# A change to a kernel

A Trainium2 kernel in raw Bass. Each change is traced through the code before it is run; then its result is given, and at the end why.

## The inputs

From the reference program:

~~~python
D_MODEL = 1024
BATCH = 1
SEQ = 256
DEPTH = 2
CHUNK = 64
HEAD_DIM = 64
ROT_DIM = HEAD_DIM // 4
ROPE_THETA = 500000.0
N_HEADS_A = 6
N_HEADS_B = 5
N_HEADS_C = 5
WIDTH_A = N_HEADS_A * HEAD_DIM
WIDTH_B = N_HEADS_B * HEAD_DIM
WIDTH_C = N_HEADS_C * HEAD_DIM
MIX_WIDTH = WIDTH_A + WIDTH_B + WIDTH_C
IDX_HEADS = 8
IDX_DIM = 64
TOPK_MAX = 256
PREV_CHUNKS = 8
BAND = (PREV_CHUNKS + 1) * CHUNK
REL_CLIP = 128
Q_BLOCK = 128
N_BRANCH = 3
FFN_HIDDEN = -(-8 * D_MODEL // (3 * 256)) * 256
RMS_EPS = 1e-6
FORGET_BIAS_LO = 2.0
FORGET_BIAS_HI = 6.0
SPLIT_SIZES = (WIDTH_A, WIDTH_A, WIDTH_A, IDX_HEADS * IDX_DIM, IDX_DIM, IDX_HEADS,
               3 * WIDTH_B, 3 * WIDTH_C, N_HEADS_C, N_BRANCH * D_MODEL)
IN_WIDTH = sum(SPLIT_SIZES)
N_MIXERS = 2
MOBA_HEADS = 16
MOBA_BLOCK = 256
MOBA_TOPK = 3
MOBA_Q_CHUNK = 32
DIL_GROUPS = ((128, 1), (512, 4), (2048, 16))
DIL_HEADS_PER_GROUP = 4
DIL_HEADS = DIL_HEADS_PER_GROUP * len(DIL_GROUPS)
DIL_BLOCK = 128
def setup_inputs(seed=0):
    out = dict(first_inputs(seed))
    for name, value in second_inputs(seed + 1).items():
        if name != "x":
            out[name + "_2"] = value
    return out
def setup_inputs(seed=0):
    import zlib
    import numpy as np
    out = dict(_drawn_inputs(seed))
    spreads = {}
    factors = {'ada_b': 3.32, 'norm1_g': 3.155}
    for name, (base, spread) in spreads.items():
        noise = np.random.default_rng([zlib.crc32(name.encode()), seed]).standard_normal(out[name].shape)
        drawn = base * np.exp(spread * noise) if base else spread * noise
        out[name] = __import__('jax').numpy.asarray(drawn.astype(out[name].dtype))
    for name, factor in factors.items():
        out[name] = (out[name] * factor).astype(out[name].dtype)
    return out
~~~

## The kernel

This version passes the check below. Parts that the changes do not touch are left out, as marked.

~~~python
from contextlib import ExitStack
import numpy as np
import concourse.bass as bass
from concourse import mybir
F32 = mybir.dt.float32
F32R = mybir.dt.float32r
I32 = mybir.dt.int32
ALU = mybir.AluOpType
ACT = mybir.ActivationFunctionType
AX_X = mybir.AxisListType.X
P = 128
S = 256
NT = S // P
D = 1024
KT = D // P
CW = 512
DEPTH = 2
DH = 64
CHUNK = 64
HA, HB, HC, HI = 6, 5, 5, 8
# ... lines 21 to 34 left out
KI = QI + HI * DH
WI = KI + DH
QB = WI + HI
# ... lines 38 to 40 left out
FC = VC + HC * DH
GATE = FC + HC
PROJ_W = GATE + 1
# ... lines 44 to 73 left out
def constants():
# ... lines 75 to 91 left out
    at, cols = {}, 0
    for name, a in parts:
        at[name] = (cols, cols + a.shape[1])
        cols += a.shape[1]
# ... lines 96 to 98 left out
        self.sem, self.name, self.known, self.new = sem, name, book[0], book[1]
        self.count = 0
    def mark(self, event):
        self.count += 1
        self.new[self.name, event] = self.count
        return 1
    def at(self, event):
        return self.known[self.name, event] if self.known else 1
def plan():
# ... lines 108 to 133 left out
    def ada(l, c):
        units = []
        for i in range(KT // UNIT_K):
# ... lines 137 to 153 left out
    def phase(parts, adas, summed=True, lead=0, tail=0):
        units = [(l, c, n) for l, c in adas for n in range(KT // UNIT_K)]
# ... lines 156 to 158 left out
        for vec_args, args in parts:
            done = []
            c = tile_chunk(*args) if args[0][0] == "fft" else chunk(*args)
            for n, u in enumerate(c["units"]):
# ... lines 163 to 166 left out
                while sent * total < (seen - lead) * len(units) and sent < len(units):
# ... lines 168 to 170 left out
                    last_ = i == KT // UNIT_K - 1
# ... lines 172 to 183 left out
    for l in range(DEPTH):
        parts = []
        for j in range(N_PROJ):
            n = min(PW, PROJ_W - j * PW)
            parts.append(((("b_in", l, j), ("b_in", l), j * PW, n), (("proj", l, j), ("w_in", l), 0, KT, j * PW, n)))
# ... lines 189 to 199 left out
        for j in range(N_GATE):
            parts.append(((("b_gate", l, j), ("b_in", l), GATE + j * CW), (("gate", l, j), ("w_in", l), 0, KT, GATE + j * CW, CW)))
# ... lines 202 to 206 left out
        for cc in range(D // CW):
            put(chunk(("wout", l, cc), ("w_out", l), 0, KT, cc * CW, CW))
# ... lines 209 to 213 left out
        parts.append((None, (("ffg", l, 0), ("w_ffn_in", l), 0, KT, 0, CW)))
        parts.append((None, (("ffu", l, 0), ("w_ffn_in", l), 0, KT, FFN, CW)))
# ... lines 216 to 225 left out
    for i in range(2):
        heads = (MOBA_H, DIL_H)[i]
        w = 3 * heads * DH
        for j in range(-(-w // CW)):
            n = min(CW, w - j * CW)
            put(chunk(("qkv", i, j), (("moba_w_qkv", "dil_w_qkv")[i],), 0, KT, j * CW, n))
# ... lines 232 to 234 left out
        put(chunk(("mi", i, 0), ("mlp_w_in", i), 0, KT, 0, CW))
# ... lines 236 to 242 left out
    for kind in ("ada", "w"):
        for n, u in enumerate(u for u in stream if u["kind"] == kind):
            u["index"] = n
    last = {}
    for c in chunks:
        place = c["pair"] if c["kind"] == "gemm" else ("ada", c["bank"])
        c["before"] = last.get(place)
        last[place] = c["key"]
    return chunks, stream
def heads_one():
    out = [dict(kind="I", h=h, q=QI + h * DH, k=KI) for h in range(HI)]
    out += [dict(kind="B", h=h, q=QB + h * DH, k=KB + h * DH, v=VB + h * DH, o=(HA + h) * DH) for h in range(HB)]
    out += [dict(kind="C", h=h, q=QC + h * DH, k=KC + h * DH, v=VC + h * DH, o=(HA + HB + h) * DH) for h in range(HC)]
# ... lines 256 to 259 left out
    kind = "MD"[i]
# ... lines 261 to 264 left out
def program(nc, ctx, dram, out, cat, book):
# ... lines 266 to 295 left out
    X, _ = place("x_rows", [P, NT, D])
    O, _ = place("o_rows", [P, NT, D])
    HT, turned_at = place("turned", [P, KT, 2, S], F32R)
    SUM_LO, _ = place("sum_low", [P, CW], F32R)
    ONES_R, _ = place("ones_rounded", [P, P], F32R)
    ONES = ONES_R[:, :].bitcast(F32)
    RAW, _ = place("raw_units", [P, NR, UNIT_K, CW])
    HI_, _ = place("hi_units", [P, NH, UNIT_K, CW], F32R)
    LO, _ = place("lo_units", [P, NH, UNIT_K, CW], F32R)
    VEC, _ = place("row_vectors", [P, NV, CW])
    PROJ, union = place("proj_rows", [P, NT, PROJ_W])
    GATES, gates_at = place("gate_rows", [P, NT, 3 * D])
    ADA_G, _ = place("ada_units", [P, NG, UNIT_K, CW], at=gates_at)
    ADA_P, _ = place("ada_units_3", [P, NPR, UNIT_K, CW], at=union)
    assert NPR * UNIT_K * CW <= NT * PROJ_W
    AT, _ = place("turned_wide", [P, DFF // P, 2, S], F32R, at=union)
    TG, _ = place("ffn_tanh", [P, 2, NT, CW], at=union + FFN // P * 2 * S * 4)
    RT, _ = place("mlp_relu", [P, 2, NT, CW], at=union + DFF // P * 2 * S * 4)
# ... lines 314 to 317 left out
    SUM_HI, _ = place("mod_rounded", [P, 6 * D], F32R, at=mod_at)
    ADA_U, _ = place("ada_units_4", [P, NU, UNIT_K, CW], at=mod_at + 6 * CW * 4)
    FIRST, _ = place("first_biases", [P, 4 * CW], at=turned_at + 4 * 2 * S * 4)
    free_at = [mod_at]
    def in_mod(name, shape):
        t, at = place(name, shape, at=free_at[0])
        free_at[0] = at + -(-int(np.prod(shape[1:])) * 4 // 32) * 32
        assert free_at[0] <= mod_at + 2 * D * 4
        return t
    QKT = in_mod("qk_turned", [P, 2, 2 * S])
    KIT = in_mod("idx_keys_turned", [P, S])
    IDX = in_mod("idx_scores", [P, 3 * P])
    KEY2 = IDX[:, 0:NT * P].rearrange("p (t n) -> p t n", t=NT)
    QKV, _ = place("qkv_rows", [P, NT, 3 * D], at=union)
    RTMP, _ = place("rotary_tmp", [P, 2, CW], at=union + DFF // P * 2 * S * 4)
    QKV_END = union + NT * 3 * D * 4
    QKT2, _ = place("qk_turned_2", [P, 3, 2 * S], at=QKV_END)
    PT2, _ = place("probs_turned_2", [P, 3, 3 * P], at=QKV_END + 3 * 2 * S * 4)
    plan_at[0] = -(-max(top) // 64) * 64
    SM, _ = place("scores", [P, 3, 3 * P])
    PT, pt_at = place("probs_turned", [P, 2, 3 * P])
    MB, mb_at = place("bias_masks", [P, HB, S])
    CM, cm_at = place("forget_masks", [P, HC, 3 * P])
    BT, _ = place("branch_turned", [P, 6, 2, S], F32R, at=mb_at)
    assert mb_at + 6 * 2 * S * 4 <= cm_at + HC * 3 * P * 4
    ADA_M, _ = place("ada_units_2", [P, NC, UNIT_K, CW], at=pt_at)
    assert pt_at + NC * UNIT_K * CW * 4 <= cm_at + HC * 3 * P * 4
    n_early, n_const = cat["inv"][1], cat["dil0"][0]
    CON, _ = place("constants", [P, n_const])
    DILM, _ = place("dilated_masks", [P, 3, S], at=cm_at)
    SMALL, _ = place("small", [P, 420])
    SQ = SM[:, :, :].rearrange("p a b -> p (a b)")[:, 0:NT * CW].rearrange("p (t n) -> p t n", t=NT)
    POS, _ = place("positions_int", [P, NT], I32)
    RB, _ = place("rel_rows", [DEPTH * HB, 2 * REL + 1], at=cm_at)
    RE, _ = place("rel_extended", [DEPTH * HB, 3 * P], at=cm_at + 2048)
    assert max(top) <= nc.sbuf_usable_end, (max(top), nc.sbuf_usable_end)
    scratch = nc.dram_tensor("rel_scratch", [DEPTH * HB, 3 * P], F32)
    def con(name):
        a, b = cat[name]
        return CON[:, a:b]
    used = [0]
    def small(n):
        used[0] += n
        assert used[0] <= 420
        return SMALL[:, used[0] - n:used[0]]
# ... lines 363 to 376 stand in the diff
    EARLY = DIL_H - 3
    def tp_user_before(pipe, h):
        return max((g for g in range(h) if pipe["tp"][g] == pipe["tp"][h]), default=-1)
    def score_bank(pipe, h):
        return BANK[pipe["sb"][h // 2 % len(pipe["sb"])][h % 2]]
    N_SM = 3
    N_HEADS = HI + HB + HC + HA
    LAST_OF_TURN = (HI + HB + HC - 1,) * 3 + (N_HEADS - 3, N_HEADS - 1)
    def sem(name):
        return ctx.enter_context(nc.semaphore(name))
    def signal(name):
        return Signal(sem(name), name, book)
    raw_in = [sem(f"raw_in{i}") for i in range(NR)]
    ada_in = {"gates": [sem(f"ada_in{i}") for i in range(NG)], "masks": [sem(f"ada_in_2_{i}") for i in range(NC)],
              "rows": [sem(f"ada_in_3_{i}") for i in range(NPR)], "upper": [sem(f"ada_in_4_{i}") for i in range(NU)],
              "mod": [sem("ada_in_5")]}
    vec_in = [sem(f"vec_in{i}") for i in range(NV)]
    x_in, c_in, pos_in, const_in, rel_in = (sem(n) for n in ("x_in", "c_in", "pos_in", "const_in", "rel_in"))
    late_const_in, first_bias_in = sem("late_const_in"), sem("first_bias_in")
    scratch_in, dil_in, out_in = sem("scratch_in"), sem("dil_in"), sem("out_in")
    bias_in = [sem(f"bias_in{h}") for h in range(HB)]
    hi_ready = signal("hi_ready")
    lo_ready = signal("lo_ready")
    unit_used = signal("unit_used")
    ada_used = signal("ada_used")
    ada_pooled = signal("ada_pooled")
    ada_multiplied = signal("ada_multiplied")
    vec_used = signal("vec_used")
    product = signal("product")
    drained = signal("drained")
    turned = signal("turned")
    turned_hi = signal("turned_hi")
    turned_lo = signal("turned_lo")
    rows = signal("rows")
    act_side = signal("act_side")
    qk_in_psum = signal("qk_in_psum")
    qk_turned = signal("qk_turned")
    scored = signal("scored")
    masked = signal("masked")
    exped = signal("exped")
    p_in_psum = signal("p_in_psum")
    p_turned = signal("p_turned")
    p_turned_act = signal("p_turned_act")
    headed = signal("headed")
# ... lines 421 to 425 left out
    chain = signal("chain")
# ... lines 427 to 460 left out
    def _(sp):
        sp.dma_start(COND, dram["c"].rearrange("b (p k) -> (b p) k", p=P)).then_inc(c_in, 16)
        sp.dma_start(CON[:, 0:n_early], dram["constants"][:, 0:n_early]).then_inc(const_in, 16)
        for item in stream:
# ... lines 465 to 491 left out
            else:
# ... lines 493 to 500 left out
                if key == dil_at:
                    sp.wait_ge(masked.sem, masked.at((DEPTH - 1, HI + HB + HC - 1)))
# ... lines 503 to 513 left out
    def _(pool):
        def gain_rows(half):
            pool.wait_ge(x_in, 16)
            g = vec_ready(pool, ("norm1_g", 0, half))
            cols = slice(half * CW, (half + 1) * CW)
            for t in range(NT):
                ins = pool.tensor_tensor(O[:, t, cols], X[:, t, cols], g, ALU.mult)
# ... lines 521 to 555 left out
    def _(pe):
# ... lines 557 to 571 left out
                pe.wait_ge(drained.sem, drained.at(c["before"]))
        def unit(c, i, A, tiles=range(NT)):
            u = c["units"][i]
            if i == 0 and tiles[0] == 0 and c["before"] is not None:
# ... lines 576 to 604 left out
                pe.wait_ge(drained.sem, drained.at(c["before"]))
            elif i == 0:
                pair_free(c)
        def turned_unit(c, i, A):
# ... lines 609 to 613 left out
            for kt in range(KT):
# ... lines 615 to 622 left out
                ins = pe.matmul(bank[:, 0:S], LO[:, s, b, at:at + P], A[:, kt, 0, :], start=False, stop=kt == KT - 1)
# ... lines 624 to 643 left out
        def turn_tile(tag, src, n, ready):
# ... lines 645 to 649 left out
            for j in range(4):
                ins = pe.transpose(BANK[(TQ, TP)[n % 2]][:, j * P:(j + 1) * P],
# ... lines 652 to 664 left out
        def ada_sum(c):
# ... lines 666 to 668 left out
            by = ada_done_by(c["units"][-1])
            pe.wait_ge(by.sem, by.at(c["units"][-1]["index"]))
# ... lines 671 to 685 left out
        def turn(tag, src, groups, n, ready, ntiles=KT):
# ... lines 687 to 691 left out
            for t in range(NT):
                for j in range(min(2, ntiles - 2 * g)):
                    ins = pe.transpose(BANK[(TQ, TP)[n % 2]][:, (j * NT + t) * P:(j * NT + t + 1) * P],
# ... lines 695 to 698 left out
                ada_sum(todo.pop(0))
        def turn_and_start(tag, src, ready, A, ntiles=KT, turned_before=0, between=None):
            n_groups = -(-ntiles // 2)
            c = todo.pop(0)
            for n in range(n_groups + 1):
                if between and n == 2:
                    ada_sum(between)
                if turned_before <= n < n_groups:
                    turn(tag, src, range(n_groups), n, ready, ntiles)
                if n:
                    pe.wait_ge(turned_lo.sem, turned_lo.at((tag, n - 1)))
                    unit(c, n - 1, A)
        def wide(tag, following):
            c = todo.pop(0)
            for i in range(len(c["units"])):
                pe.wait_ge(turned_lo.sem, turned_lo.at((tag, 0, 1) if i < CW // P // 2 else (tag, "tile", 2 * i + 1)))
                unit(c, i, AT)
            sums()
            ending(AT, following)
        def attention(tag, heads, src, weave, pipe):
            real = lambda h: 0 <= h < len(heads) and heads[h]["kind"] != "I"
            def weigh_head(h):
                if real(h):
                    bank = BANK[pipe["tp"][h]]
                    copied = p_turned_act if pipe["act_copies"] and h % 2 else p_turned
                    pe.wait_ge(copied.sem, copied.at((tag, h)))
                    v = heads[h]["v"]
                    pt = pipe["pt"][:, h % pipe["n_pt"], :]
                    pe.matmul(bank[:, 384:448], pt[:, 0:P], src[:, 0, v:v + DH], start=True, stop=True)
                    pe.matmul(bank[:, 448:512], pt[:, P:2 * P], src[:, 0, v:v + DH], start=True, stop=False)
                    pe.matmul(bank[:, 448:512], pt[:, 2 * P:3 * P], src[:, 1, v:v + DH], start=False, stop=True)\
                        .then_inc(headed.sem, headed.mark((tag, h)))
            def turn_head(h):
                if real(h):
                    pe.wait_ge(exped.sem, exped.at((tag, h)))
                    if real(tp_user_before(pipe, h)):
                        pe.wait_ge(head_out.sem, head_out.at((tag, tp_user_before(pipe, h))))
                    bank = BANK[pipe["tp"][h]]
                    for at, cols in ((0, slice(S, S + P)), (P, slice(0, P)), (2 * P, slice(P, S))):
                        ins = pe.transpose(bank[:, at:at + P], SM[:, h % N_SM, cols], con("ident"))
                    ins.then_inc(p_in_psum.sem, p_in_psum.mark((tag, h)))
            for k in range(len(heads) + pipe["weigh"]):
                h = k - pipe["score"]
                if 0 <= h < len(heads) and h % 2 == 0:
# ... lines 743 to 750 stand in the diff
                        pe.wait_ge(drained.sem, drained.at(("ada", tag, (7, 9)[tag])))
                    slot = h // 2 % pipe["n_qk"]
                    kk = KIT[:, :] if heads[h]["kind"] == "I" else pipe["qk"][:, slot, S:2 * S]
                    for n in range(2):
                        rows_ = slice(n * DH, (n + 1) * DH)
                        pe.matmul(score_bank(pipe, h + n)[:, 0:S], pipe["qk"][rows_, slot, P:S], kk[rows_, :], start=True, stop=True)
                    for n in range(2):
                        rows_ = slice(n * DH, (n + 1) * DH)
                        pe.matmul(score_bank(pipe, h + n)[:, S:S + P], pipe["qk"][rows_, slot, 0:P], kk[rows_, 0:P], start=True, stop=True)\
                            .then_inc(scored.sem, scored.mark((tag, h + n)))
                if k < len(heads) and k % 2 == 0:
                    one, two = heads[k], heads[k + 1]
                    assert one["kind"] == "I" or two["k"] - one["k"] == two["q"] - one["q"] == DH
                    if k >= 2:
                        pe.wait_ge(qk_turned.sem, qk_turned.at((tag, k // 2 - 1)))
                    if one["kind"] == "A" and k - 1 in BRANCH_TURNS:
                        pe.wait_ge(turned_lo.sem, turned_lo.at((("o", tag), BRANCH_TURNS[k - 1])))
                    with_k = one["kind"] != "I" or one["h"] == 0
                    if one["kind"] == "I" and one["h"] == 0:
                        pe.wait_ge(act_side.sem, act_side.at(("keys", tag)))
                    for what, at in (("q", 0), ("k", S))[:2 if with_k else 1]:
                        for t in range(NT):
                            cols = KEY2[:, t, :] if one[what] == two[what] else src[:, t, one[what]:one[what] + 2 * DH]
                            ins = pe.transpose(BANK[TQ][:, at + t * P:at + (t + 1) * P], cols, con("ident"))
                    ins.then_inc(qk_in_psum.sem, qk_in_psum.mark((tag, k // 2)))
                if pipe["turn"] == pipe["weigh"]:
                    turn_head(k - pipe["turn"])
                    weave(k)
                    weigh_head(k - pipe["weigh"])
                else:
                    weigh_head(k - pipe["weigh"])
                    weave(k)
                    turn_head(k - pipe["turn"])
        def x_rows(i):
            def ready(t, half):
                if t == 0:
                    return rows, ("h", "final" if i == 0 else ("end2", 0), 0, half)
                return vec_used, ("final_g", half) if i == 0 else ("ln_mlp_b", 0, half)
            return ready
        pe.wait_ge(const_in, 16)
        pe.wait_ge(rows.sem, rows.at("ones"))
        def shift_sum(half, bank):
            for j in range(4):
                ins = pe.matmul(bank[:, 4 * half + j:4 * half + j + 1], MOD[:, half * CW + j * P:half * CW + (j + 1) * P], ONES[:, :][:, 0:1],
# ... lines 795 to 797 left out
        def second_scale(c, bank):
            pe.matmul(bank[:, :], ONES[:, :][0:64, :], FIRST[0:64, 3 * CW:4 * CW], start=True, stop=False)
            for u in c["units"]:
                pe.wait_ge(ada_in[u["home"]][u["slot"]], 16 * (u["turn"] + 1))
                for k in range(UNIT_K):
                    kt = u["i"] * UNIT_K + k
                    ins = pe.matmul(bank[:, :], COND[:, kt:kt + 1].to_broadcast([P, P]), ada_raw(u)[:, k, :], start=False, stop=kt == KT - 1)
# ... lines 805 to 821 left out
        for l in range(DEPTH):
# ... lines 823 to 852 left out
            def weave(k, l=l):
                if 3 <= k < 3 + HC + 1:
# ... lines 855 to 873 left out
            def forget_products(l, c):
                if c == 0:
                    pe.wait_ge(rows.sem, rows.at(("logf", l)))
                    pe.wait_ge(late_const_in, 16)
                    lf = LF.rearrange("p (t h) -> p t h", t=NT)
                    pe.matmul(BANK[TP][:, 0:HC], con("tri")[:, P:2 * P], lf[:, 0, :], start=True, stop=True)
                    pe.matmul(BANK[TP][:, HC:2 * HC], con("tri")[:, S:3 * P], lf[:, 0, :], start=True, stop=False)
                    pe.matmul(BANK[TP][:, HC:2 * HC], con("tri")[:, P:S], lf[:, 1, :], start=False, stop=True)\
                        .then_inc(forget.sem, forget.mark((l, "cols")))
                    return
                pe.wait_ge(rows.sem, rows.at(("forget cols", l) if c == 1 else ("forget mask", l, c - 2)))
                pe.matmul(BANK[TP][:, 0:S], LF[:, c - 1:c].to_broadcast([P, P]), con("tri")[:, P:3 * P], start=True, stop=False)
                pe.matmul(BANK[TP][:, 0:S], LF[:, HC + c - 1:HC + c].to_broadcast([P, P]), con("tri")[:, 0:S], start=False, stop=True)\
                    .then_inc(forget.sem, forget.mark((l, c - 1)))
            attention(l, heads, PROJ, weave, ONE)
# ... lines 889 to 910 left out
            first_turn = lambda l=l: turn_ffn(pe, turned, turned_lo, rows, drained, ("a", l), 0, CW // P, BANK, TQ, TP, O, con)
# ... lines 912 to 915 left out
        for i in range(2):
# ... lines 917 to 930 left out
            first_turn = lambda i=i: turn_ffn(pe, turned, turned_lo, rows, drained, ("a2", i), 0, CW // P, BANK, TQ, TP, O, con)
# ... lines 932 to 963 left out
    def _(act):
# ... lines 965 to 978 left out
        def turn_hi(tag, A, ntiles=KT, order=None, part=slice(None)):
            for m, g in list(enumerate(order or range(-(-ntiles // 2))))[part]:
                n = min(2, ntiles - 2 * g)
                act.wait_ge(turned.sem, turned.at((tag, g)))
                act.activation(A[:, 2 * g:2 * g + n, 0, :], BANK[(TQ, TP)[m % 2]][:, 0:n * S].rearrange("p (k s) -> p k s", k=n),
                               ACT.Copy).then_inc(turned_hi.sem, turned_hi.mark((tag, g)))
        def first_hi(half):
            act.wait_ge(rows.sem, rows.at(("shift", half)))
            for g in (2 * half, 2 * half + 1):
                act.wait_ge(turned.sem, turned.at((("n1", 0), g)))
                for k in (2 * g, 2 * g + 1):
                    ins = act.activation(HT[:, k, 0, :], BANK[(TQ, TP)[g % 2]][:, k % 2 * S:(k % 2 + 1) * S], ACT.Identity,
                                         bias=SHIFT[:, k:k + 1])
                ins.then_inc(turned_hi.sem, turned_hi.mark((("n1", 0), g)))
        def turn_hi_ffn(tag, j, n):
            for t in range(NT):
                act.wait_ge(turned.sem, turned.at((tag, j, t)))
                act.activation(AT[:, 4 * j:4 * j + n, 0, t * P:(t + 1) * P], BANK[(TQ, TP)[t]][:, 0:n * P].rearrange("p (k s) -> p k s", k=n),
# ... lines 997 to 1000 left out
        def turn_hi_tile(tag, A, n):
            t, half = n // 2, n % 2
            act.wait_ge(turned.sem, turned.at((tag, "tile", n)))
            act.activation(A[:, 4 * half:4 * half + 4, 0, t * P:(t + 1) * P],
                           BANK[(TQ, TP)[n % 2]][:, :].rearrange("p (k s) -> p k s", k=4), ACT.Copy)\
# ... lines 1006 to 1016 left out
            act.activation(NMR[:, 0:1], con("eps")[:, 0:1], ACT.Sqrt).then_inc(act_chain.sem, act_chain.mark(("table", tag)))
        def root(tag, dst, src, eps, scale):
            act.wait_ge(rows.sem, rows.at(("var", tag)))
            act.activation(dst, src, ACT.Sqrt, scale=scale, bias=con("eps")[:, eps:eps + 1])\
                .then_inc(act_side.sem, act_side.mark(("root", tag)))
        def across_norm(key, tag, rms, next_tag):
            m = min(SPLIT, len(by_key[key]["units"]))
            upto = last_unit[key] + 1 + NH - m
            prep(upto)
            bring_root_table(tag)
            for t in range(NT):
                if rms:
                    squares(tag, 1, (rows, ("x", key, t)), (t,), pair_banks(key) if tag == "final" else None)
                    root((tag, t), RSTD[:, t:t + 1], STAT[:, t:t + 1], 0, 1.0 / D)
                else:
                    root((tag, t), RSTD[:, t:t + 1], MV[:, 2 * t + 1:2 * t + 2], 1, 1.0)
                for half in range(2):
                    prep(upto + min(m, 2 * t + half + 1))
                    if next_tag is not None:
                        turn_hi_tile(next_tag, HT, 2 * t + half)
        def heads_hi(l, n):
            act.wait_ge(turned.sem, turned.at((("o", l), n)))
            for (A, k, nk, lo, hi), at in turned_parts(n):
                ins = act.activation(A[lo:hi, k:k + nk, 0, :], BANK[TQ][lo:hi, at * S:(at + nk) * S].rearrange("p (k s) -> p k s", k=nk), ACT.Copy)
            ins.then_inc(turned_hi.sem, turned_hi.mark((("o", l), n)))
        def attention(tag, heads, weave, pipe):
            for k in range(len(heads) + (pipe["turn"] if pipe["act_copies"] or heads[0]["kind"] == "I" else pipe["score"])):
                weave(k)
                if k < len(heads) and k % 2 == 0:
                    hd, p = heads[k], k // 2
                    bank = BANK[TQ]
                    slot = pipe["qk"][:, p % pipe["n_qk"], :]
                    act.wait_ge(qk_in_psum.sem, qk_in_psum.at((tag, p)))
                    if p >= pipe["n_qk"]:
                        act.wait_ge(scored.sem, scored.at((tag, 2 * (p - pipe["n_qk"]) + 1)))
                    if hd["kind"] == "I":
                        if hd["h"] == 0:
                            act.activation(KIT[:, :], bank[:, S:2 * S], ACT.Copy)\
                                .then_inc(act_chain.sem, act_chain.mark(("kit", tag)))
                        act.activation(slot[:, 0:S], bank[:, 0:S], ACT.Copy)\
                            .then_inc(qk_turned.sem, qk_turned.mark((tag, p)))
                    else:
                        act.activation(slot, bank[:, :], ACT.Copy)\
                            .then_inc(qk_turned.sem, qk_turned.mark((tag, p)))
# ... lines 1061 to 1070 stand in the diff
                    act.activation(SM[:, h % N_SM, S:S + P], SM[:, h % N_SM, S:S + P], ACT.Exp, bias=NM[:, m:m + 1], scale=-1.0,
                                   accum_out=RS[:, m:m + 1])
                    act.activation(SM[:, h % N_SM, 0:S], SM[:, h % N_SM, 0:S], ACT.Exp, bias=NM[:, m + 1:m + 2], scale=-1.0,
                                   accum_out=RS[:, m + 1:m + 2]).then_inc(exped.sem, exped.mark((tag, h)))
                h = k - pipe["turn"]
                if pipe["act_copies"] and h >= 0 and h % 2:
                    act.wait_ge(p_in_psum.sem, p_in_psum.at((tag, h)))
                    if h >= pipe["n_pt"]:
                        act.wait_ge(headed.sem, headed.at((tag, h - pipe["n_pt"])))
                    act.activation(pipe["pt"][:, h % pipe["n_pt"], :], BANK[pipe["tp"][h]][:, 0:3 * P], ACT.Copy)\
                        .then_inc(p_turned_act.sem, p_turned_act.mark((tag, h)))
                if heads[0]["kind"] == "I" and k in BRANCH_TURNS:
                    heads_hi(tag, BRANCH_TURNS[k])
        def bias_rows(l):
            for h in range(HB):
                rel = bass.AP(scratch, (l * HB + h) * 3 * P, [[1, P], [1, S]])
                act.dma_start(MB[:, h, :], rel).then_inc(bias_in[h], 16)
        act.dma_start(RB[:, :], dram["rel_bias"].rearrange("l h r -> (l h) r")).then_inc(rel_in, 16)
        act.dma_start(POS[:, :], dram["positions"].rearrange("b (t p) -> (b p) t", p=P),
                      allow_slow_non_contiguous=True).then_inc(pos_in, 16)
        act.wait_ge(c_in, 16)
        act.activation(CT, COND, ACT.Tanh, scale=0.5).then_inc(act_side.sem, act_side.mark("cond"))
        act.wait_ge(cleared.sem, cleared.at("ones"))
        act.wait_ge(rows.sem, rows.at("cleared"))
        act.dma_start(FIRST[0:1, :], dram["ada_b"][0:1, 0:4 * CW]).then_inc(first_bias_in, 16)
        act.wait_ge(const_in, 16)
        bring_root_table(("n1", 0))
        act.wait_ge(x_in, 16)
        for half in range(2):
            squares(("n1", 0), half, (act_side, "cond"))
        root(("n1", 0), RSTD, STAT[:, 0:NT], 0, 1.0 / D)
        for what, dst in (("sin", SIN), ("cos", COS)):
            act.wait_ge(rows.sem, rows.at(what))
            act.activation(dst, dst, ACT.Sin).then_inc(act_side.sem, act_side.mark(what))
        act.wait_ge(rows.sem, rows.at("rel"))
        act.dma_start(scratch[:, :], RE[:, :]).then_inc(scratch_in, 16)
        prep(2)
        for l in range(DEPTH):
            if l == 0:
                first_hi(0)
                prep(NH)
                first_hi(1)
                prep(NH + 3)
                act.wait_ge(scratch_in, 16)
                bias_rows(0)
            for j in range(N_PROJ):
                prep_chunk(("proj", l, j))
                if j == 3:
                    prep_chunk(("proj", l, j), NH + 2)
                    act.wait_ge(rows.sem, rows.at(("keys", l)))
                    wi = PROJ[:, :, WI:WI + HI]
                    act.activation(wi, wi, ACT.Copy, scale=float(np.float32(HI ** -0.5 * DH ** -0.5)))
                    act.activation(KEY2.rearrange("p t (two d) -> p t two d", two=2),
                                   PROJ[:, :, KI:KI + DH].unsqueeze(2).to_broadcast([P, NT, 2, DH]), ACT.Copy)\
# ... lines 1125 to 1133 left out
            def weave(k, l=l):
                if k == 1:
                    act.wait_ge(rows.sem, rows.at(("nabs", l)))
                    act.activation(ZE, ZA, ACT.Exp).then_inc(act_side.sem, act_side.mark(("ze", l)))
                if k == 2:
                    act.wait_ge(rows.sem, rows.at(("zu", l)))
                    act.activation(ZL, ZU, ACT.Ln).then_inc(act_side.sem, act_side.mark(("zl", l)))
# ... lines 1141 to 1163 left out
            for n in range(CW // P, FFN // P):
# ... lines 1165 to 1167 left out
                gate, up = (tile_product(act, ("fft", l, n), 0), pair_banks(("fft", l, n))[1]) if l == 0 else (BANK[TQ], BANK[TP])
# ... lines 1169 to 1178 left out
        for i in range(2):
# ... lines 1180 to 1182 left out
            def weave(k, i=i):
                if i and k == DIL_H + TWO[1]["score"]:
# ... lines 1185 to 1193 left out
            for t in range(NT):
                ins = act.activation(RT[:, 0, t, :], banks[t][:, :], ACT.Relu)
            ins.then_inc(act_side.sem, act_side.mark(("relu", i, 0)))
            for n in range(CW // P, DFF // P, 2):
# ... lines 1198 to 1200 left out
                for m in (n, n + 1):
                    act.wait_ge(rows.sem, rows.at(("sum", i, m)))
                    act.activation(RTN[:, m % 4, :], BANK[(TQ, TP)[m % 2]][:, 0:S], ACT.Relu).then_inc(act_side.sem, act_side.mark(("relu tile", i, m)))
                    prep_chunk(("mit", i, n), NH - 1 if m == n else NH)
                    hidden_hi(("a2", i), m, BANK[(TQ, TP)[m % 2]][:, 0:S])
# ... lines 1206 to 1208 left out
    def _(dve):
# ... lines 1210 to 1234 left out
        def ada_upto(n):
            while ada_done[0] < len(ada_units) and ada_units[ada_done[0]][0] < n:
# ... lines 1237 to 1241 left out
                cols = slice(u["c"] * CW, (u["c"] + 1) * CW)
# ... lines 1243 to 1245 left out
                for k in range(UNIT_K):
                    kt = u["i"] * UNIT_K + k
                    if kt == 0 and (u["l"], u["c"]) == (0, 1):
                        dve.wait_ge(cleared.sem, cleared.at("ones"))
                        dve.wait_ge(first_bias_in, 16)
                        link(v.scalar_tensor_tensor(partial, raw[:, k, :], COND[:, kt:kt + 1], FIRST[:, cols], ALU.mult, ALU.add))
# ... lines 1252 to 1255 left out
                    total = MOD[:, cols] if kt == KT - 1 and not in_two(u["l"], u["c"]) else partial
# ... lines 1257 to 1259 left out
                if u["i"] == KT // UNIT_K - 1 and in_two(u["l"], u["c"]):
                    link(ins)
                    link(v.tensor_copy(SUM_HI[:, cols], partial))
# ... lines 1263 to 1265 left out
                    ins = v.tensor_tensor(SUM_LO[:, :], partial, SUM_HI[:, cols].bitcast(F32), ALU.subtract)
                tell(ins, ada_used, u["index"])
        def ada_drain(key):
            _, l, c = key
            cols = slice(c * CW, (c + 1) * CW)
# ... lines 1271 to 1274 left out
            if name is None:
                tell(v.tensor_tensor(MOD[:, cols], bank[:, :], b, ALU.add), drained, key)
# ... lines 1277 to 1279 left out
            tell(v.scalar_tensor_tensor(MOD[:, cols], bank[:, :], 1.0, g, ALU.add, ALU.mult), drained, key)
# ... lines 1281 to 1292 left out
        def turn_lo(tag, A, ntiles=KT, order=None, part=slice(None)):
            for m, g in list(enumerate(order or range(-(-ntiles // 2))))[part]:
                n = min(2, ntiles - 2 * g)
                dve.wait_ge(turned_hi.sem, turned_hi.at((tag, g)))
                tell(v.tensor_tensor(A[:, 2 * g:2 * g + n, 1, :], BANK[(TQ, TP)[m % 2]][:, 0:n * S].rearrange("p (k s) -> p k s", k=n),
                                A[:, 2 * g:2 * g + n, 0, :].bitcast(F32), ALU.subtract),
                    turned_lo, (tag, g))
        def turn_lo_ffn(tag, j, n):
            for t in range(NT):
                dve.wait_ge(turned_hi.sem, turned_hi.at((tag, j, t)))
                tell(v.tensor_tensor(AT[:, 4 * j:4 * j + n, 1, t * P:(t + 1) * P], BANK[(TQ, TP)[t]][:, 0:n * P].rearrange("p (k s) -> p k s", k=n),
# ... lines 1304 to 1310 left out
        def turn_lo_tile(tag, A, n):
# ... lines 1312 to 1314 left out
            tell(v.tensor_tensor(part[:, :, 1, :], BANK[(TQ, TP)[n % 2]][:, :].rearrange("p (k s) -> p k s", k=4),
                                 part[:, :, 0, :].bitcast(F32), ALU.subtract), turned_lo, (tag, "tile", n))
        def scaled(half, coef, tiles=range(NT), to=None):
            for t in tiles:
                cols = slice(half * CW, (half + 1) * CW)
                ins = v.tensor_tensor(to[t][:, :] if to else O[:, t, cols], X[:, t, cols], MOD[:, coef + half * CW:coef + (half + 1) * CW], ALU.mult)
# ... lines 1321 to 1327 left out
        def first_rows(half):
            cols = slice(half * CW, (half + 1) * CW)
# ... lines 1330 to 1332 left out
            for t in range(NT):
                ins = v.scalar_tensor_tensor(O[:, t, cols], bank[:, :], RR[:, t:t + 1], O[:, t, cols], ALU.mult, ALU.mult)
            say(ins, ("h", ("n1", 0), half))
            ada_drained.append(scale)
        def first_shift(half):
            shift = ("ada", 0, half)
            bank = product_ready(dve, shift)[0]
            say(v.tensor_copy(SHIFT[:, 4 * half:4 * half + 4], bank[:, 4 * half:4 * half + 4]), ("shift", half))
            ada_drained.append(shift)
        def first_lo(half):
            for g in (2 * half, 2 * half + 1):
                dve.wait_ge(turned_hi.sem, turned_hi.at((("n1", 0), g)))
                for k in (2 * g, 2 * g + 1):
                    ins = v.scalar_tensor_tensor(HT[:, k, 1, :], BANK[(TQ, TP)[g % 2]][:, k % 2 * S:(k % 2 + 1) * S], SHIFT[:, k:k + 1],
# ... lines 1347 to 1365 left out
        def across_rms(key, gain, factor, tag, coef, shift, next_tag):
# ... lines 1367 to 1373 left out
            def norm(t):
# ... lines 1375 to 1383 left out
                        tell(ins, drained, key)
                    else:
                        link(ins)
                if t == 0:
                    dve.wait_ge(act_side.sem, act_side.at(("squares", tag, 0)))
                    add_squares()
                reciprocal_root(tag, t)
                for half, bank in ((0, first), (1, second)):
                    cols = slice(half * CW, (half + 1) * CW)
                    if coef is not None:
                        say(v.scalar_tensor_tensor(O[:, t, cols], bank[:, :], RR[:, t:t + 1],
                                                   MOD[:, shift + half * CW:shift + (half + 1) * CW], ALU.mult, ALU.add),
                            ("h", tag, t, half))
                        continue
                    g = vec_ready(dve, ("final_g", half))
                    ins = v.scalar_tensor_tensor(X[:, t, cols], bank[:, :], RR[:, t:t + 1], g, ALU.mult, ALU.mult)
                    if t:
                        vec_free(("final_g", half), ins)
                    else:
                        say(ins, ("h", tag, t, half))
            across_norm(take, norm, next_tag)
        def vec_free(name, ins):
            tell(ins, vec_used, name)
        def attention(tag, heads, mask_of, weave, pipe, outputs, late=None):
            real = lambda h: 0 <= h < len(heads) and heads[h]["kind"] != "I"
            def put_out(h):
                if real(h):
                    outputs(h, heads[h], BANK[pipe["tp"][h]])
            def copy_turned(h):
                if real(h) and not (pipe["act_copies"] and h % 2):
                    dve.wait_ge(p_in_psum.sem, p_in_psum.at((tag, h)))
                    if real(h - pipe["n_pt"]):
                        dve.wait_ge(headed.sem, headed.at((tag, h - pipe["n_pt"])))
                    tell(v.tensor_copy(pipe["pt"][:, h % pipe["n_pt"], :], BANK[pipe["tp"][h]][:, 0:3 * P]), p_turned, (tag, h))
            for k in range(len(heads) + pipe["weigh"]):
                weave(k)
                h = k - pipe["score"]
                if 0 <= h < len(heads):
                    hd = heads[h]
                    if hd["kind"] == "I":
                        dve.wait_ge(act_side.sem, act_side.at(("keys", tag)))
                        dve.wait_ge(exped.sem, exped.at((tag, h)))
                        for t, cols in ((1, slice(0, S)), (0, slice(S, S + P))):
                            acc = IDX[:, cols]
                            if h == 0:
# ... lines 1429 to 1435 stand in the diff
                        if h >= N_SM and heads[h - N_SM]["kind"] != "I":
                            dve.wait_ge(p_in_psum.sem, p_in_psum.at((tag, h - N_SM)))
                        m1, m0 = mask_of(hd)
                        m = 2 * h
                        bank = score_bank(pipe, h)
                        v.tensor_tensor_reduce(SM[:, h % N_SM, S:S + P], bank[:, S:S + P], m0, -SCALE, -PICKED, ALU.add, ALU.min, NM[:, m:m + 1])
                        tell(v.tensor_tensor_reduce(SM[:, h % N_SM, 0:S], bank[:, 0:S], m1, -SCALE, -PICKED, ALU.add, ALU.min, NM[:, m + 1:m + 2]),
                             masked, (tag, h))
                if pipe["turn"] == pipe["weigh"]:
                    copy_turned(k - pipe["turn"])
                    late(k)
                    put_out(k - pipe["weigh"])
                else:
                    put_out(k - pipe["weigh"])
                    copy_turned(k - pipe["turn"])
                    late(k)
        def scaled_output(tag):
            def put(h, hd, bank):
                m = 2 * h
                if h % 2 == 0:
                    dve.wait_ge(exped.sem, exped.at((tag, h + 1)))
                    link(v.reciprocal(RR[:, m:m + 4], RS[:, m:m + 4]))
                dve.wait_ge(headed.sem, headed.at((tag, h)))
                tell(v.tensor_tensor(O[:, :, hd["o"]:hd["o"] + DH], bank[:, 384:512].rearrange("p (t d) -> p t d", t=NT),
                                RR[:, m:m + 2].unsqueeze(2).to_broadcast([P, NT, DH]), ALU.mult),
                    head_out, (tag, h))
            return put
        link(v.memset(FIRST[0:32, CW:4 * CW], 0.0))
        say(v.memset(FIRST[64:128, CW:4 * CW], 0.0), "cleared")
        dve.wait_ge(c_in, 16)
        dve.wait_ge(act_side.sem, act_side.at("cond"))
        link(v.scalar_tensor_tensor(COND, CT, 1.0, COND, ALU.add, ALU.mult))
        say(v.tensor_scalar(COND, COND, 0.5, None, ALU.mult), "cond")
        dve.wait_ge(const_in, 16)
        say(v.tensor_scalar(ONES_R[:, :], con("ident"), 0.0, 1.0, ALU.mult, ALU.add), "ones")
        def tables():
            dve.wait_ge(rel_in, 16)
            link(v.tensor_copy(RE[:, 0:S], RB[:, 1:S + 1]))
            say(v.tensor_copy(RE[:, S:3 * P], RB[:, 2 * REL:2 * REL + 1].to_broadcast([DEPTH * HB, P])), "rel")
        def angles():
            dve.wait_ge(pos_in, 16)
            dve.wait_ge(const_in, 16)
            link(v.tensor_copy(POSF, POS[:, :]))
            for t in range(NT):
                link(v.tensor_scalar(ANG[:, 8 * t:8 * t + 8], con("inv"), POSF[:, t:t + 1], None, ALU.mult))
# ... lines 1481 to 1504 left out
        for l in range(DEPTH):
# ... lines 1506 to 1512 left out
            tmp = SM[:, :, :].rearrange("p a b -> p (a b)")
            def tables_to_psum():
                v.tensor_copy(BANK[TP][:, 0:NT * 8], COS)
                link(v.tensor_copy(BANK[TP][:, NT * 8:2 * NT * 8], SIN))
            def rope(col, n, l, event=None):
                for t in range(NT):
                    hv = PROJ[:, t, col:col + n * DH].rearrange("p (h d) -> p h d", d=DH)
                    x1, x2 = hv[:, :, 0:8], hv[:, :, 8:16]
                    cs, sn = (BANK[TP][:, at + 8 * t:at + 8 * t + 8].unsqueeze(1).to_broadcast([P, n, 8]) for at in (0, NT * 8))
                    a, c = (BANK[TP][:, at:at + 8 * n].rearrange("p (h d) -> p h d", d=8) for at in (P, 2 * P))
# ... lines 1523 to 1533 left out
            for j in range(N_PROJ):
# ... lines 1535 to 1539 left out
                for t in range(NT):
                    for at, to, m in proj_pieces(j):
                        ins = v.tensor_tensor(PROJ[:, t, to:to + m], banks[t][:, at:at + m], b[:, at:at + m], ALU.add)
# ... lines 1543 to 1553 left out
            z = PROJ[:, :, FC:FC + HC]
            as2 = lambda a: a.rearrange("p (t h) -> p t h", t=NT)
            link(v.tensor_scalar(as2(ZN), z, -1.0, None, ALU.mult))
            say(v.tensor_tensor(as2(ZA), as2(ZN), z, ALU.min), ("nabs", l))
            def log_forget(step, l=l):
                if step == 0:
                    dve.wait_ge(act_side.sem, act_side.at(("ze", l)))
                    say(v.tensor_scalar(ZU, ZE, 1.0, None, ALU.add), ("zu", l))
                    link(v.scalar_tensor_tensor(ZD, ZU, -1.0, ZE, ALU.add, ALU.subtract))
                    link(v.reciprocal(ZA, ZU))
                    link(v.tensor_tensor(ZD, ZD, ZA, ALU.mult))
                else:
                    dve.wait_ge(act_side.sem, act_side.at(("zl", l)))
                    link(v.tensor_tensor(ZL, ZL, ZD, ALU.subtract))
                    say(v.scalar_tensor_tensor(LF, ZN, 0.0, ZL, ALU.max, ALU.add), ("logf", l))
# ... lines 1569 to 1581 left out
            def weave(k, l=l):
# ... lines 1583 to 1586 left out
                if k == 3:
                    dve.wait_ge(forget.sem, forget.at((l, "cols")))
                    say(v.tensor_copy(F8, BANK[TP][:, 0:2 * HC]), ("forget cols", l))
                elif 4 <= k < 4 + HC:
                    c = k - 4
                    dve.wait_ge(forget.sem, forget.at((l, c)))
                    v.scalar_tensor_tensor(CM[:, c, 0:S], BANK[TP][:, 0:S], F8[:, HC + c:HC + c + 1], con("causal"), ALU.subtract, ALU.add)
                    say(v.scalar_tensor_tensor(CM[:, c, S:S + P], BANK[TP][:, 0:P], F8[:, c:c + 1], con("causal")[:, P:S], ALU.subtract, ALU.add),
# ... lines 1595 to 1599 left out
            def late(k, l=l):
                if k == HI + HB + HC + ONE["score"]:
# ... lines 1602 to 1612 left out
                if 0 <= r < TOPK // 8:
                    for a, cols in ((0, slice(0, S)), (8, slice(S, S + P))):
                        ins = v.max(MAX8[:, a:a + 8], IDX[:, cols])
                    link(ins)
                    for a, cols in ((0, slice(0, S)), (8, slice(S, S + P))):
                        ins = v.match_replace(IDX[:, cols], MAX8[:, a:a + 8], IDX[:, cols], PICKED)
# ... lines 1619 to 1679 left out
            for n in range(CW // P, FFN // P):
                key = ("fft", l, n)
                g, u = (bank[:, 0:S] for bank in (pair_banks(key) if l == 0 else (BANK[TQ], BANK[TP])))
# ... lines 1683 to 1699 left out
            hidden_lo(("a", l), FFN // P - 1, pair_banks(("fft", l, FFN // P - 1))[1][:, 0:S] if l == 0 else BANK[TP][:, 0:S])
# ... lines 1701 to 1742 left out
        for i in range(2):
# ... lines 1744 to 1771 left out
            else:
# ... lines 1773 to 1784 left out
                def group_weights(k):
                    if k == DIL_H + TWO[1]["score"] - 1:
# ... lines 1787 to 1791 left out
                    if k == DIL_H + TWO[1]["score"]:
                        dve.wait_ge(exped.sem, exped.at((("two", 1), DIL_H - 1)))
# ... lines 1794 to 1801 left out
                        for t in range(NT):
                            ot = O[:, t, 0:EARLY * DH].rearrange("p (h d) -> p h d", d=DH)
                            by = ww.rearrange("p (h t) -> p h t", t=NT)[:, 0:EARLY, t:t + 1].to_broadcast([P, EARLY, DH])
                            say(v.tensor_tensor(ot, ot, by, ALU.mult), "weighted" if t == NT - 1 else "weighting")
# ... lines 1806 to 1814 left out
            for n in range(CW // P, DFF // P, 2):
                key = ("mit", i, n)
                for m in (n, n + 1):
                    h = BANK[(TQ, TP)[m % 2]][:, 0:S]
# ... lines 1819 to 1821 left out
                    if m > CW // P:
                        hidden_lo(("a2", i), m - 1, BANK[(TQ, TP)[(m - 1) % 2]][:, 0:S])
                    dve.wait_ge(act_side.sem, act_side.at(("relu tile", i, m)))
                    say(v.tensor_tensor(h, RTN[:, m % 4, :], h, ALU.mult), (("a2", i), "hidden", m))
            hidden_lo(("a2", i), DFF // P - 1, BANK[TP][:, 0:S])
            residual(("mo", i, 0))
            across_ln(("mo", i, 1), ("end2", i), ("ln_mlp_g", "ln_mlp_b", i), ("x", 1) if i == 0 else None)
def turn_ffn(pe, turned, turned_lo, rows, drained, tag, j, n, BANK, TQ, TP, O, con):
    signal_, event = (drained, ("ffu", tag[1], j)) if tag[0] == "a" else (rows, (*tag, j))
    pe.wait_ge(signal_.sem, signal_.at(event))
    for t in range(NT):
        if j:
            pe.wait_ge(turned_lo.sem, turned_lo.at((tag, j - 1, t)))
        for k in range(n):
            ins = pe.transpose(BANK[(TQ, TP)[t]][:, k * P:(k + 1) * P],
# ... lines 1837 to 1839 left out
    chunks, _ = plan()
# ... lines 1841 to 1853 left out
def in_tiles(inputs):
    out = {}
    for name, to in (("w_ffn_in", "w_ffn_tiles"), ("mlp_w_in_2", "mlp_w_tiles_2")):
        w = np.asarray(inputs[name])
        tiles = w.reshape(w.shape[0], KT, P, -1, P).transpose(0, 3, 2, 1, 4)
# ... lines 1859 to 1871 left out
~~~

## The check

Each version is built for the chip and then run in the instruction-level simulator with its race detector on. The run must end, and the outputs must be finite and agree with the reference within bounds. A version can fail by a data race, a semaphore race, a deadlock, NaN or inf, wrong values, a read of memory that it has not written, or a refusal by the build. The simulator fills memory that was never written with NaN and refuses most reads of bytes that still belong to an earlier tile.

## Change 1, to the kernel above

~~~diff
--- before.py
+++ after.py
@@ -363,14 +363,15 @@
     COND, CT = small(KT), small(KT)
     POSF, ANG, KR, RED, COS, SIN = (small(NT), *(small(NT * 8) for _ in range(5)))
     MAX8 = small(16)
-    ZN, ZA, ZE, ZU, ZL, ZD, LF, F8 = (small(NT * HC) for _ in range(8))
+    FIRST_SHIFT, ZA, ZE, ZL, LF, F8 = (small(NT * HC) for _ in range(6))
     MX, NM, RS, RR = (small(48) for _ in range(4))
     STAT = small(24)
-    SHIFT = ZN[:, 0:KT]
+    SHIFT = FIRST_SHIFT[:, 0:KT]
     MV, RSTD, NMR = small(4), small(2), small(2)
     BANK = [ctx.enter_context(nc.psum_tensor(f"bank{i}", [P, CW], F32)) for i in range(8)]
     SB_ = (4, 5)
     TQ, TP = 6, 7
+    ZN, ZU, ZD = (BANK[TP][:, 3 * P + n * NT * HC:3 * P + (n + 1) * NT * HC] for n in range(3))
     ONE = dict(score=1, turn=3, weigh=3, qk=QKT, pt=PT, n_pt=2, n_qk=2, sb=(SB_,), tp=(TP,) * (HI + HB + HC + HA - 2) + SB_, act_copies=False)
     TWO = [dict(score=3, turn=5, weigh=7, qk=QKT2, pt=PT2, n_pt=3, n_qk=3, sb=(SB_, (0, 2)), tp=tp, act_copies=True)
            for tp in ([(TP, 3, 1)[h % 3] for h in range(MOBA_H)], [(TP, 3, 1)[h % 3] for h in range(DIL_H - 2)] + [*SB_])]
@@ -743,8 +744,7 @@
                     pe.wait_ge(qk_turned.sem, qk_turned.at((tag, h // 2)))
                     last = h + 1 - 2 * len(pipe["sb"])
                     if last >= 0:
-                        by = exped if heads[last]["kind"] == "I" else masked
-                        pe.wait_ge(by.sem, by.at((tag, last)))
+                        pe.wait_ge(masked.sem, masked.at((tag, last)))
                     if h == 2 and heads[0]["kind"] != "I":
                         pe.wait_ge(drained.sem, drained.at(("qkv", tag[1], -(-3 * len(heads) * DH // CW) - 1)))
                     if h == 0 and heads[0]["kind"] == "I":
@@ -1061,10 +1061,8 @@
                 h = k - pipe["score"]
                 if 0 <= h < len(heads) and heads[h]["kind"] == "I":
                     act.wait_ge(scored.sem, scored.at((tag, h)))
-                    if h >= N_SM:
-                        act.wait_ge(masked.sem, masked.at((tag, h - N_SM)))
-                    act.activation(SM[:, h % N_SM, :], score_bank(pipe, h)[:, 0:3 * P], ACT.Relu)\
-                        .then_inc(exped.sem, exped.mark((tag, h)))
+                    score = score_bank(pipe, h)[:, 0:3 * P]
+                    act.activation(score, score, ACT.Relu).then_inc(exped.sem, exped.mark((tag, h)))
                 elif 0 <= h < len(heads):
                     act.wait_ge(masked.sem, masked.at((tag, h)))
                     m = 2 * h
@@ -1429,7 +1427,7 @@
                                 prev = con("band")[:, 0:S] if t else con("band")[:, P:S]
                             else:
                                 prev = acc
-                            ins = v.scalar_tensor_tensor(acc, SM[:, h % N_SM, cols], PROJ[:, t, WI + h:WI + h + 1], prev, ALU.mult, ALU.add)
+                            ins = v.scalar_tensor_tensor(acc, score_bank(pipe, h)[:, cols], PROJ[:, t, WI + h:WI + h + 1], prev, ALU.mult, ALU.add)
                         tell(ins, masked, (tag, h))
                     else:
                         dve.wait_ge(scored.sem, scored.at((tag, h)))
~~~

### Trace

1. Diff, in order.
 a. Small buffers: `ZN, ZU, ZD` leave `SMALL`, `FIRST_SHIFT` enters it, and `SHIFT` aliases `FIRST_SHIFT`.
 b. `ZN, ZU, ZD` become slices of `BANK[TP]` (bank 7), starting at column 384.
 c. PE, before the score matmuls: the wait is always on `masked`, where it was `exped` for index heads.
 d. ACT, index heads: relu runs in place on `score_bank`, columns 0:384. The wait on `masked` for `h - N_SM` goes away.
 e. DVE, index heads: the product reads `score_bank(pipe, h)` instead of `SM`.

2. Sizes. NT*HC = 2*5 = 10. `SHIFT` takes 8 of the 10 columns of `FIRST_SHIFT`. Eight slices become six, so `SMALL` loses 20 columns and the assertion at 420 still holds. The PSUM slices are ZN 384:394, ZU 394:404 and ZD 404:414, inside one 512-column bank. `first_shift` writes `SHIFT` before announcing ("shift", half), and `first_hi` waits on that event. This part is sound.

3. Operand legality of the moved slices. `tensor_scalar(as2(ZN), z, ...)` writes fp32 PSUM. `tensor_tensor(as2(ZA), as2(ZN), z, ...)` has one PSUM input. `ZD, ZU, -1.0, ZE` has one, `reciprocal(ZA, ZU)` one, `ZD, ZD, ZA` one, and the `LF` instruction reads ZN in PSUM with ZL in SBUF. The Trainium skill's PSUM page allows VectorE at most one tensor input from PSUM, and every instruction keeps to that. `ACT.Ln` may read ZU from PSUM.

4. Does the in-place relu meet a PE write? Index pair 0,1 uses banks 4 and 5, and so does pair 2,3. ACT waits `scored` of h, which is attached to the second matmul group of that head. For h=2, PE computes last = 2+1-2 = 1 and waits masked 1. DVE marks masked 1 after waiting exped 1, so relu and both DVE reads of heads 0 and 1 are complete. For h=6 it waits masked 5; for h=8, masked 7; for h=10, masked 9. Each index head does mark `masked` through `tell(ins, masked, (tag, h))`. Reuse is ordered.

5. ACT on bank 5 (h=1) can overlap DVE on bank 4 (h=0), which is a different bank. ACT returns to bank 4 only after scored 2, which follows masked 1. The DVE instruction has `score_bank` as its only PSUM tensor; `IDX`, the mask and the `PROJ` scalar are in SBUF. Columns 0:256 feed t=1 and 256:384 feed t=0, as the matmuls wrote them. Values are unchanged.

6. Does the new PE wait close a cycle? PE at k=3 waits masked 1, which DVE produces at k=2. DVE's wait for forget "cols" comes at k=3, after that. PE at k=5 waits masked 3, marked by DVE at k=4, whose weave needs forget (l, 0). PE marks that in its weave at k=4, before reaching k=5. PE at k=7 waits masked 5 from DVE k=6, needing forget (l, 2), which PE marks at k=6. At k=9, masked 7 needs DVE k=8 and forget (l, 4), marked by PE at k=8. The printed lines show no cycle. Some weave lines are left out.

7. Does `SM` lose an ordering? Its first attention writer is now DVE at h=8, slot 2. DVE has waited `exped` for all index heads, and so follows ACT's earlier instructions, including its squares in `SM`. For h=8, 9 and 10, `heads[h - N_SM]` is an index head that no longer touches `SM`; h=11 waits p_in_psum 8. Earlier PE transposes precede PE's `scored` marks. No hole here.

8. Is bank 7 free while ZN is live? Rope scratch uses columns 0:32, 128 onward and 256 onward. With n heads the last part ends at 256+8n, which stays at or below 384 up to n=16. PE's `forget_products` at c=0 waits ("logf", l), announced by the last reader of ZN. Head transposes into bank 7 begin at k = 8+3 = 11. Attention's q and k transposes go to `TQ`. No printed PE write strikes the live slices, though lines 855 to 873 are left out.

9. ACT and DVE inside bank 7. DVE step 0 runs `say(v.tensor_scalar(ZU, ZE, 1.0, ...), ("zu", l))`, then directly `link(v.scalar_tensor_tensor(ZD, ZU, -1.0, ZE, ...))`, `link(v.reciprocal(ZA, ZU))` and `link(v.tensor_tensor(ZD, ZD, ZA, ...))`. ACT at k=2 waits ("zu", l), then runs `act.activation(ZL, ZU, ACT.Ln)` and marks ("zl", l). DVE waits on zl only in the other step, before `ZL, ZL, ZD`.

10. Is anything between zu and zl ordering these? After zu fires, ACT reads columns 394:404 of bank 7 on all partitions. DVE over the same interval reads 394:404 and writes 404:414 of that bank. `link` belongs to DVE's own chain and carries no ACT completion. ACT has no wait for the ZD instructions and DVE none for Ln until the next step. Both layers have the pair.

11. Do disjoint columns close it? With ZU and ZD in SBUF the byte ranges raised no conflict: the shared ZU access was read against read. In PSUM the Trainium skill's PSUM page states that two different engines on one bank and 32-partition quadrant collide even at disjoint columns, reads against reads included. Here both cover all four quadrants of bank 7. The surrounding code also orders by bank: `turn_head` waits `head_out` before writing columns 0:384 although the output occupies 384:512. So the pair is an unordered bank access.

12. Other moved accesses. The ZN write and the ZA minimum are DVE alone, and ACT's Exp reads ZA from SBUF. ZN's last read follows zl, hence follows Ln. PE enters bank 7 only after logf. The exposed interval is that of step 9.

13. Forecast. The score-bank rewrite holds and has no printed deadlock. The fault to expect is Ln on ACT against the ZD sequence on DVE in bank 7, released together by zu. Actual overlap depends on ACT having reached k=2, and a detector that compares only bytes would let it through, which leaves a real chance of a pass.

Verdict before the run: it fails with a data race (chance of passing: 35 in 100).

### Result

The version failed with a data race.

~~~text
PsumBankConflict: PSUM bank conflict (core 0): Activation READ(bank7) and the earlier DVE WRITE(bank7) both use PSUM bank 7, partitions 0-31, and nothing orders them: the earlier instruction is DVE instruction #159 and engine Activation is only synchronized with DVE instructions through #158.
Prior Instruction I-14829 : DVE TensorScalarPtr wait:S[rows]>=14 out=[dt.float32@bank7_set+404:[[512, 128], [1, 10]]] in=[dt.float32@bank7_set+394:[[512, 128], [1, 10]], -1, dt.float32@small_84_set+134:[[420, 128], [1, 10]]] op0=AluOpType.add reverse0=False op1=AluOpType.subtract reverse1=False apply_transpose=False is_tensor_scalar_addr=False is_scalar_tensor_tensor=True is_tensor_tensor_scan=False negate_second_output=False  update:S[chain]++1
Current Instruction I-12199 : ACT Activation wait:S[rows]>=14 out=[dt.float32@small_84_set+144:[[420, 128], [1, 10]]] in=[dt.float32@bank7_set+394:[[512, 128], [1, 10]], 0, 1, 0] func=ActivationFunctionType.Ln  update:S[act_side]++1
~~~

## Trying a fix

Steps 9 to 11 found it. DVE #159 is the `ZD` write at `bank7_set+404`; ACT's `Ln` reads `ZU` at `+394`. Both wait for `rows` >= 14, the ("zu", l) mark of #158, and nothing orders them against each other.

~~~diff
--- before.py
+++ after.py
@@ -1557,8 +1557,8 @@
                 if step == 0:
                     dve.wait_ge(act_side.sem, act_side.at(("ze", l)))
-                    say(v.tensor_scalar(ZU, ZE, 1.0, None, ALU.add), ("zu", l))
+                    link(v.tensor_scalar(ZU, ZE, 1.0, None, ALU.add))
                     link(v.scalar_tensor_tensor(ZD, ZU, -1.0, ZE, ALU.add, ALU.subtract))
                     link(v.reciprocal(ZA, ZU))
-                    link(v.tensor_tensor(ZD, ZD, ZA, ALU.mult))
+                    say(v.tensor_tensor(ZD, ZD, ZA, ALU.mult), ("zu", l))
                 else:
                     dve.wait_ge(act_side.sem, act_side.at(("zl", l)))
~~~

The mark now comes from the last `ZD` instruction, so `Ln` follows the whole step, and step 1 re-enters bank 7 only after ("zl", l). There is still one `rows` mark, and none of the delayed instructions waits for ACT, so no cycle arises. The slices and in-place relu stay. What remains is a left-out DVE instruction on bank 7 between the two steps, likely absent, or another fault that the first one hid. Chance of passing: 77 in 100.

The patched version passed the check.

The run confirms that the moved mark closes the pair, in both layers, since `log_forget` serves each. The patched version was not run on a chip. The patch cures the fault and keeps the whole change. It gives up the overlap of Ln with three DVE instructions; all three touch bank 7, so the order is no more than this placement needs. That left-out lines hold no further DVE access between the steps was the forecast's guess, and no conflict was reported.

## Why change 1 failed

The rule is the one on the Trainium skill's PSUM page: two different engines on one bank and 32-partition quadrant must be ordered, even at disjoint columns or read against read. Before the change `ZU` and `ZD` were `SMALL` slices in SBUF, where two reads of `ZU` and a write to separate bytes do not conflict.

A chip would be exposed too: by the skill page, overlapping accesses raise `PSUM_COLLISION` and can return wrong data. Whether they overlap in time is not run.

The trace in hindsight. The forecast of a failure was right, and steps 9 to 11 decided it. The result settles step 13's doubt about a detector that "compares only bytes": this one compares banks. Step 10's "Both layers have the pair" follows from the code, but the message shows one instance only. Steps 6 and 8 left their closures open to omitted weave lines. The patched version keeps the score-bank rewrite and all three bank 7 slices, and it passed the simulator, so neither a cycle nor a bank 7 clash with PE was found there; that settles nothing about the chip. The trace named no second fault, and the run showed none.

To carry over. When small buffers move from SBUF into one PSUM bank, list every PE, ACT and DVE access to that bank between each event and the next wait, and require an order for each pair that is on two different engines and in the same 32-partition quadrant, even at disjoint columns or read against read.
